# A change to a kernel

A Trainium2 kernel in Tile. Each change is traced through the code before it is run; then its result is given, and at the end why.

## The inputs

From the reference program:

~~~python
D_MODEL = 1024
BATCH = 1
SEQ = 256
DEPTH = 2
RET_HEADS = 4
RET_DK = 64
RET_DV = 128
RET_CHUNK = 128
ROPE_BASE = 10000.0
POOL_GROUPS = 4
POOL_DIM = 128
POOL_WINDOWS = (2, 4, 8, 16)
GDN_HEADS = 4
GDN_DK = 128
GDN_DV = 128
GDN_CONV = 4
GDN_CHUNK = 64
BRANCH_W = 512
N_BRANCH = 3
MOE_GROUPS = 4
MOE_EXPERTS_PER_GROUP = 4
MOE_TOP_K = 2
MOE_HIDDEN = 512
N_EXPERTS = MOE_GROUPS * MOE_EXPERTS_PER_GROUP
DEEPNORM_ALPHA = (2 * DEPTH) ** 0.25
DEEPNORM_BETA = (8 * DEPTH) ** -0.25
LN_EPS = 1e-5
RMS_EPS = 1e-6
IN_SIZES = (RET_HEADS * RET_DK, RET_HEADS * RET_DK, RET_HEADS * RET_DV, RET_HEADS * RET_DV,
            POOL_GROUPS * POOL_DIM,
            GDN_HEADS * GDN_DK, GDN_HEADS * GDN_DK, GDN_HEADS * GDN_DV, GDN_HEADS * GDN_DV,
            GDN_HEADS, GDN_HEADS,
            N_BRANCH * D_MODEL)
IN_COLS = sum(IN_SIZES)
kernel_name = "hybrid_retention_pool_gdn_hiermoe_deepnorm"
~~~

The reference program's inputs, by name, type and shape:

~~~text
x: float32 [1, 256, 1024]
w_in: float32 [2, 1024, 7176]
pool_w: float32 [2, 4, 128, 128]
pool_scale: float32 [2, 512]
conv_w: float32 [2, 4, 1536]
A_log: float32 [2, 4]
dt_bias: float32 [2, 4]
gdn_norm_w: float32 [2, 128]
w_branch: float32 [2, 3, 512, 1024]
w_out: float32 [2, 1024, 1024]
ln1_g: float32 [2, 1024]
ln1_b: float32 [2, 1024]
router_coarse_w: float32 [2, 1024, 4]
router_coarse_b: float32 [2, 4]
router_fine_w: float32 [2, 1024, 16]
router_fine_b: float32 [2, 16]
w_gate: float32 [2, 16, 1024, 512]
w_up: float32 [2, 16, 1024, 512]
w_down: float32 [2, 16, 512, 1024]
ln2_g: float32 [2, 1024]
ln2_b: float32 [2, 1024]
~~~

## The kernel

This version passes the check below. Parts that the changes do not touch are left out, as marked.

~~~python
import math
from contextlib import ExitStack
import numpy as np
import concourse.bass as bass
import concourse.tile as tile
from concourse import mybir
from concourse._compat import with_exitstack
F32 = mybir.dt.float32
F32R = mybir.dt.float32r
I32 = mybir.dt.int32
AF = mybir.ActivationFunctionType
ALU = mybir.AluOpType
AX = mybir.AxisListType
ET = mybir.EngineType
PSUM = bass.MemoryType.PSUM
P = 128
T = 256
D = 1024
DEPTH = 2
ALPHA = (2 * DEPTH) ** 0.25
LN_EPS = 1e-5
RMS_EPS = 1e-6
WINDOWS = (2, 4, 8, 16)
SLOTS = 32
NE = 16
PRE = 3
BIG = 1e30
COL = {"rqk": 0, "rv": 512, "rg": 1024, "pu": 1536, "gq": 2048, "gk": 2560, "gv": 3072, "gz": 3584,
       "ba": 4096, "gate": 4104}
CONST = {}
_at = 0
for _n, _w in (("ident", P), ("sel32", 32), ("sel4", 4), ("lt", P), ("maskd", P), ("mlev", 6 * P), ("tri", P), ("ones", P), ("iota", P),
               ("band", 4 * 256 + 4 * P), ("decay", 4 * 256), ("cos", 64), ("sin", 64), ("rank", 4), ("mhalf", 16)):
    CONST[_n] = (_at, _w)
    _at += _w
CONST_W = _at
def make_consts():
    c = np.zeros((P, CONST_W), np.float32)
    def put(name, a):
        o, w = CONST[name]
        c[:, o:o + w] = np.asarray(a, np.float64).reshape(P, w)
    j = np.arange(P)[:, None]
    i = np.arange(P)[None, :]
    causal = (j <= i) & (j // 64 == i // 64)
    put("ident", np.eye(P))
    put("lt", causal)
    put("maskd", np.where(causal, 0.0, -BIG))
    put("mlev", np.stack([(i // (2 * b) == j // (2 * b)) & ((i // b) % 2 == 1) & ((j // b) % 2 == 0)
                          for b in (1, 2, 4, 8, 16, 32)], 1))
    put("tri", j < i)
    put("ones", np.ones((P, P)))
    put("iota", np.broadcast_to(np.arange(P), (P, P)))
    t = np.arange(256)[None, :]
    band = []
    for w in WINDOWS:
        cnt = np.minimum(t + 1, w)
        band.append(((t - j >= 0) & (t - j < w)) / cnt - (t == j))
    band2 = [((i - j >= 0) & (i - j < w)) / w - (i == j) for w in WINDOWS]
    put("band", np.concatenate([np.concatenate(band, 1), np.concatenate(band2, 1)], 1))
    lg = np.log(1.0 - np.exp2(-5.0 - np.arange(4)))
    put("decay", np.stack([np.where(t >= j, np.exp(np.maximum(t - j, 0) * lg[h]), 0.0) for h in range(4)], 1) * 0.125)
    freq = (np.float32(10000.0) ** (-np.arange(32, dtype=np.float32) / np.float32(32))).astype(np.float32)
    ang = (np.arange(T, dtype=np.float32)[:, None] * freq[None, :]).astype(np.float32).astype(np.float64)
    ang = ang.reshape(2, P, 32).transpose(1, 0, 2)
    put("cos", np.cos(ang))
    put("sin", np.sin(ang))
    put("rank", np.broadcast_to(np.array([4.0, 3.0, 2.0, 1.0]), (P, 4)))
    put("mhalf", np.full((P, 16), -0.5))
    put("sel32", j % 32 == np.arange(32)[None, :])
    put("sel4", j == 32 * np.arange(4)[None, :])
    return c
@with_exitstack
def trunk(ctx: ExitStack, tc: tile.TileContext, x, w_in, pool_w, pool_scale, conv_w, A_log, dt_bias, gdn_norm_w,
          w_branch, w_out, ln1_g, ln1_b, rc_w, rc_b, rf_w, rf_b, w_gate, w_up, w_down, ln2_g, ln2_b, consts, out,
          dbg=None):
    nc = tc.nc
    dbg = dbg or {}
    cpool = ctx.enter_context(tc.tile_pool(name="cpool", bufs=1))
    pool = ctx.enter_context(tc.tile_pool(name="pool", bufs=1))
    pa = ctx.enter_context(tc.tile_pool(name="pa", bufs=4, space=PSUM))
    pt = ctx.enter_context(tc.tile_pool(name="pt", bufs=4, space=PSUM))
    uid = [0]
    def mk(shape, tag, dt=F32, bufs=1, pool_=None):
        uid[0] += 1
        return (pool_ or pool).tile(shape, dt, tag=tag, name=f"{tag}_{uid[0]}", bufs=bufs)
    def ps_a():
        return mk([P, 512], "a", bufs=4, pool_=pa)
    def ps_t():
        return mk([P, 512], "t", bufs=4, pool_=pt)
    def ps4():
        return ps_t().rearrange("p (h i) -> p h i", h=4)
    def ps2():
        return ps_t().rearrange("p (h i) -> p h i", h=2)
    def page(tag, dt=F32, bufs=1, n=1024):
        return mk([P, n], tag, dt, bufs)
    def h4(t):
        return t.rearrange("p (h i) -> p h i", h=4)
    def bh4(t):
        return t.rearrange("p (b h i) -> p b h i", b=2, h=4)
    def dump(name, ap):
        if name in dbg:
            nc.gpsimd.dma_start(dbg[name], ap)
    def small(tag, shape, dt=F32, bufs=1):
        return mk(shape, "s_" + tag, dt, bufs)
    xt = cpool.tile([P, 2, D], F32, name="xt")
    cst = cpool.tile([P, CONST_W], F32, name="cst")
    first_w = CONST["lt"][0]
    for b in range(2):
        nc.sync.dma_start(xt[:, b, :], x[0, b * P:(b + 1) * P, :])
        if b == 0:
            nc.sync.dma_start(cst[:, 0:first_w], consts[:, 0:first_w])
    def C(name):
        o, w = CONST[name]
        return cst[:, o:o + w]
    ident, lt, maskd, tri, ones = C("ident"), C("lt"), C("maskd"), C("tri"), C("ones")
    sel32, sel4 = C("sel32"), C("sel4")
    mlev = C("mlev").rearrange("p (l i) -> p l i", l=6)
    iota, rank = C("iota"), C("rank")
    band0 = C("band")[:, 0:1024].rearrange("p (g t) -> p g t", g=4)
    band1 = C("band")[:, 1024:1536].rearrange("p (g t) -> p g t", g=4)
    decay = C("decay").rearrange("p (h t) -> p h t", h=4)
    cosb = C("cos").rearrange("p (b f) -> p b f", b=2)
    sinb = C("sin").rearrange("p (b f) -> p b f", b=2)
    R = [mk([P, 2048], f"R{i}") for i in range(5)]
    Mb = [mk([P, 2048], f"M{i}") for i in range(8)]
    chan = cpool.tile([P, 104], F32, name="chan")
    def load_prep():
        nc.sync.dma_start(cst[:, first_w:], consts[:, first_w:])
        prep = page("zs", bufs=2, n=512)
        nc.sync.dma_start(prep[0:96, 0:P], conv_w.rearrange("l i (c p) -> (l i c) p", p=P))
        nc.sync.dma_start(prep[96:104, 0:P], pool_scale.rearrange("l (g p) -> (l g) p", p=P))
        pch = ps_t()
        nc.tensor.transpose(pch[:, 0:104], prep[0:104, 0:P], ident[0:104, 0:104])
        nc.vector.tensor_copy(chan, pch[:, 0:104])
    ring = list(R)
    def unit(src, cond=None):
        r = ring.pop(0)
        ring.append(r)
        view = r.rearrange("p (a b) -> p a b", a=src.shape[1])
        if cond is None:
            nc.sync.dma_start(view, src)
        else:
            nc.sync.dma_start(view, src, cond=cond)
        return view
    def rows(ap2):
        return ap2.rearrange("(p k) c -> p k c", p=P)
    def kp(ap2):
        return ap2.rearrange("(k p) c -> p k c", p=P)
    def rstd_of(src_var, n, eps, tag):
        ve = small(tag + "v", [P, n])
        nc.vector.tensor_scalar_add(ve, src_var, eps)
        r = small(tag, [P, n])
        nc.gpsimd.tensor_tensor(r, ve, C("mhalf")[:, 0:n], op=ALU.pow)
        return r
    def layer_norm(b, halves, g_bc, b_bc):
        st = small("lnst", [P, 2, 6], bufs=2)
        mv = small("lnmv", [P, 2], bufs=2)
        for c in range(2):
            nc.vector.bn_stats(st[:, c, :], halves[c])
        nc.vector.bn_aggr(mv, st)
        r = rstd_of(mv[:, 1:2], 1, LN_EPS, "lnr")
        for c in range(2):
            s = slice(512 * c, 512 * c + 512)
            nc.vector.scalar_tensor_tensor(xt[:, b, s], halves[c], mv[:, 0:1], g_bc[:, s], op0=ALU.subtract, op1=ALU.mult)
        for c in range(2):
            s = slice(512 * c, 512 * c + 512)
            nc.vector.scalar_tensor_tensor(xt[:, b, s], xt[:, b, s], r, b_bc[:, s], op0=ALU.mult, op1=ALU.add)
    def bcast(t, src, n):
        nc.gpsimd.dma_start(t[:, 0:n], src.to_broadcast([P, n]))
        return t[:, 0:n]
    def transpose_rows(src, b, evac):
        s = src.rearrange("p (c k) -> p k c", k=8)
        for q in range(2):
            p = ps4()
            for j in range(4):
                nc.tensor.transpose(p[:, j, :], s[:, 4 * q + j, :], ident)
            evac(p, slice(4 * q, 4 * q + 4), slice(b * P, (b + 1) * P))
    def split_evac(hi, lo):
        def f(p, ks, ts_):
            nc.scalar.copy(hi[:, ks, ts_], p)
            nc.vector.tensor_sub(lo[:, ks, ts_], p, hi[:, ks, ts_])
        return f
    def split_w(src):
        wh = mk([P, 1024], "wh", F32R, 3)
        wl = mk([P, 1024], "wl", F32R, 2)
        nc.scalar.copy(wh, src)
        nc.vector.tensor_sub(wl, src, wh)
        return wh, wl
    def mm3(acc, hi, lo, wh, wl, first, last):
        nc.tensor.matmul(acc, hi, wh, start=first, stop=False)
        nc.tensor.matmul(acc, lo, wh, start=False, stop=False)
        nc.tensor.matmul(acc, hi, wl, start=False, stop=last)
    def mh(t):
        return t[:, None, :].to_broadcast([P, 4, P])
    def flat(v):
        return v.rearrange("p a b -> p (a b)")
    tbs = [slice(0, P), slice(P, T)]
    for l in range(DEPTH):
# ... lines 199 to 202 left out
        def proj(c0):
            acc = [ps_a(), ps_a()]
            for hf in range(2):
                u = unit(rows(w_in[l])[:, 4 * hf:4 * hf + 4, c0:c0 + 512])
                for q in range(2):
                    wh, wl = split_w(flat(u[:, 2 * q:2 * q + 2, :]))
                    for kk in range(2):
                        k = 4 * hf + 2 * q + kk
                        s = slice(kk * 512, kk * 512 + 512)
                        for b in range(2):
                            mm3(acc[b], xh[:, k, tbs[b]], xl[:, k, tbs[b]], wh[:, s], wl[:, s], k == 0, k == 7)
            return acc
        def gdn_conv(which, ci, cv):
            acc = proj(COL[which])
            tok = page("tok", bufs=2).rearrange("p (b c) -> p b c", b=2)
            for b in range(2):
                nc.scalar.copy(tok[:, b, :], acc[b])
            if l == 0 and ci == 1:
                load_prep()
            for hp in range(2):
                p = ps2()
                for hh in range(2):
                    h = 2 * hp + hh
                    for b in range(2):
                        nc.tensor.transpose(p[:, hh, tbs[b]], tok[:, b, h * P:(h + 1) * P], ident)
                for hh in range(2):
                    h = 2 * hp + hh
                    def w(i):
                        c = l * 48 + i * 12 + ci * 4 + h
                        return chan[:, c:c + 1]
                    nc.scalar.activation(cv[:, h, :], p[:, hh, :], AF.Identity, scale=w(3))
                    for s in (1, 2, 3):
                        nc.vector.scalar_tensor_tensor(cv[:, h, s:], p[:, hh, 0:T - s], w(3 - s), cv[:, h, s:],
                                                       op0=ALU.mult, op1=ALU.add)
            nc.scalar.activation(flat(cv), flat(cv), AF.Silu)
            return cv
        K = gdn_conv("gk", 1, h4(Mb[0][:, 0:1024]))
        Q = gdn_conv("gq", 0, h4(Mb[0][:, 1024:2048]))
        V = gdn_conv("gv", 2, h4(Mb[5][:, 0:1024]))
        def sm(tag, shape=None):
            return small(tag, shape or [P, 2, 4])
        wba = sm("wba", [P, 8, 32])
        nc.vector.memset(wba, 0.0)
        nc.gpsimd.dma_start(wba[:, :, 0:8], rows(w_in[l])[:, :, COL["ba"]:COL["ba"] + 8])
        p = ps_t()
        for i in range(2):
            for xp, src in enumerate((xh, xl)):
                for j in range(4):
                    k = 4 * i + j
                    nc.tensor.matmul(p[32 * j:32 * j + 32, 0:T], wba[:, k, :], src[:, k, :].bitcast(F32),
                                     start=i == 0 and xp == 0, stop=i == 1 and xp == 1, tile_position=(0, 32 * j))
        part = page("t2", bufs=2, n=512)
        nc.scalar.copy(part[:, 0:T], p[:, 0:T])
        pba = ps_t()[:, 0:16].rearrange("p (b c) -> p b c", b=2)
        for b in range(2):
            nc.tensor.matmul(pba[:, b, :], part[:, tbs[b]], sel32[:, 0:8], start=True, stop=True)
        ea = bcast(sm("ea", [P, 4]), A_log[l:l + 1, :], 4)
        dtb = bcast(sm("dtb", [P, 4]), dt_bias[l:l + 1, :], 4)
        def bc2(t):
            return t[:, None, :].to_broadcast([P, 2, 4])
        beta, xa, nx, ex, sp, z2, g = (sm(n) for n in ("beta", "xa", "nx", "ex", "sp", "z2", "g"))
        nc.scalar.activation(ea, ea, AF.Exp)
        nc.scalar.activation(beta, pba[:, :, 0:4], AF.Exp, scale=-1.0)
# ... lines 266 to 292 left out
        for hh in range(2):
# ... lines 294 to 306 left out
        U, E = bh4(Mb[1][:, 0:1024]), bh4(Mb[1][:, 1024:2048])
# ... lines 308 to 388 left out
        WT = bh4(Mb[0][:, 0:1024])
        UU = U
# ... lines 391 to 400 left out
        GO = bh4(Mb[5][:, 0:1024])
# ... lines 402 to 442 left out
        def new_y():
            return mk([P, 4, T], "yh", F32R), mk([P, 4, T], "yl", F32R)
        def lift(r, yh, yl):
            gates = [page("tok", bufs=2) for b in range(2)]
            for half in range(2):
                acc = proj(COL["gate"] + r * 1024 + half * 512)
                for b in range(2):
                    nc.scalar.activation(gates[b][:, half * 512:half * 512 + 512], acc[b], AF.Sigmoid)
            acc = [[ps_a(), ps_a()], [ps_a(), ps_a()]]
            for hf in range(2):
                u = unit(kp(w_branch[l, r])[:, 2 * hf:2 * hf + 2, :])
                for kk in range(2):
                    k = 2 * hf + kk
                    wh, wl = split_w(u[:, kk, :])
                    for half in range(2):
                        s = slice(half * 512, half * 512 + 512)
                        for b in range(2):
                            mm3(acc[b][half], yh[:, k, tbs[b]], yl[:, k, tbs[b]], wh[:, s], wl[:, s], k == 0, k == 3)
            for b in range(2):
                first = mixed[b] is None
                if first:
                    mixed[b] = page(f"mix{b}")
                for half in range(2):
                    s = slice(half * 512, half * 512 + 512)
                    if first:
                        nc.vector.tensor_tensor(mixed[b][:, s], acc[b][half], gates[b][:, s], op=ALU.mult)
                    else:
                        nc.vector.tensor_tensor(gates[b][:, s], acc[b][half], gates[b][:, s], op=ALU.mult)
                        nc.vector.tensor_add(mixed[b][:, s], mixed[b][:, s], gates[b][:, s])
        def transpose_y(src, b, yh, yl):
            p = ps4()
            for h in range(4):
                nc.tensor.transpose(p[:, h, :], src[:, h, :], ident)
            nc.scalar.copy(yh[:, :, tbs[b]], p)
            nc.vector.tensor_sub(yl[:, :, tbs[b]], p, yh[:, :, tbs[b]])
# ... lines 478 to 502 left out
        for hh in range(2):
# ... lines 504 to 541 left out
        yh, yl = new_y()
        for q in range(2):
            p = ps2()
            for gg in range(2):
# ... lines 546 to 548 left out
                nc.tensor.matmul(p[:, gg, P:T], pu[:, 0, gs], band0[:, gi, P:T], start=True, stop=False)
                nc.tensor.matmul(p[:, gg, P:T], pu[:, 1, gs], band1[:, gi, :], start=False, stop=True)
            nc.vector.tensor_copy(pT[:, 2 * q:2 * q + 2, :], p)
            p = ps2()
            for gg in range(2):
                gi = 2 * q + gg
                nc.tensor.matmul(p[:, gg, :], pw[:, gi, :], pT[:, gi, :], start=True, stop=True)
            for gg in range(2):
                gi = 2 * q + gg
                psc = chan[:, 96 + 4 * l + gi:97 + 4 * l + gi]
                nc.scalar.activation(yh[:, gi, :], p[:, gg, :], AF.Identity, scale=psc)
                nc.vector.scalar_tensor_tensor(yl[:, gi, :], p[:, gg, :], psc, yh[:, gi, :],
                                               op0=ALU.mult, op1=ALU.subtract)
        lift(1, yh, yl)
        yh, yl = new_y()
        for b in range(2):
            transpose_y(ro[:, b], b, yh, yl)
        lift(0, yh, yl)
        acc = proj(COL["gz"])
        nwb = bcast(sm("nwb", [P, P]), gdn_norm_w[l:l + 1, :], P)
        nwz = Dm
        for b in range(2):
            nc.scalar.activation(nwz[:, b], h4(acc[b]), AF.Silu)
            nc.gpsimd.tensor_mul(nwz[:, b], nwz[:, b], mh(nwb))
            for h in range(4):
                nc.vector.scalar_tensor_tensor(GO[:, b, h, :], GO[:, b, h, :], orr[:, b, h:h + 1], nwz[:, b, h, :],
                                               op0=ALU.mult, op1=ALU.mult)
        yh, yl = new_y()
        for b in range(2):
            transpose_y(GO[:, b], b, yh, yl)
        lift(2, yh, yl)
        for b in range(2):
            dump(f"mixed{l}_{b}", mixed[b])
        mxh = mk([P, 8, T], "xh", F32R)
        mxl = mk([P, 8, T], "xl", F32R)
        for b in range(2):
            transpose_rows(mixed[b], b, split_evac(mxh, mxl))
        lng = bcast(page("tok", bufs=2), ln1_g[l:l + 1, :], D)
        lnb = bcast(page("tok", bufs=2), ln1_b[l:l + 1, :], D)
        acc = [[ps_a(), ps_a()], [ps_a(), ps_a()]]
        for u4 in range(4):
            u = unit(rows(w_out[l])[:, 2 * u4:2 * u4 + 2, :])
            ws = [split_w(u[:, kk, :]) for kk in range(2)]
            order = [(kk, b) for kk in range(2) for b in range(2)] if u4 < 3 else [(kk, b) for b in range(2) for kk in range(2)]
# ... lines 593 to 598 left out
        for b in range(2):
            for half in range(2):
                s = slice(half * 512, half * 512 + 512)
                nc.vector.scalar_tensor_tensor(xt[:, b, s], xt[:, b, s], ALPHA, acc[b][half], op0=ALU.mult, op1=ALU.add)
            layer_norm(b, [xt[:, b, 0:512], xt[:, b, 512:1024]], lng, lnb)
        dump(f"x1_{l}", xt)
        wr = small("wr", [P, 8, 32])
        nc.vector.memset(wr, 0.0)
        nc.gpsimd.dma_start(wr[:, :, 0:4], rows(rc_w[l]))
        nc.gpsimd.dma_start(wr[:, :, 4:20], rows(rf_w[l]))
        rb = small("rb", [P, 20])
        nc.gpsimd.dma_start(rb[:, 0:4], rc_b[l:l + 1, :].to_broadcast([P, 4]))
        nc.gpsimd.dma_start(rb[:, 4:20], rf_b[l:l + 1, :].to_broadcast([P, 16]))
        xT = mk([P, 8, T], "xh")
        def ev32(p, ks, ts_):
            nc.scalar.copy(xT[:, ks, ts_], p)
        for b in range(2):
            transpose_rows(xt[:, b, :], b, ev32)
        p = ps_t()
        for i in range(2):
            for j in range(4):
                k = 4 * i + j
                nc.tensor.matmul(p[32 * j:32 * j + 32, 0:T], wr[:, k, :], xT[:, k, :],
                                 start=i == 0, stop=i == 1, tile_position=(0, 32 * j))
        part = page("zs", bufs=2, n=512)
        nc.vector.tensor_copy(part[:, 0:T], p[:, 0:T])
        plg = ps_t()[:, 0:40].rearrange("p (b c) -> p b c", b=2)
        for b in range(2):
            nc.tensor.matmul(plg[:, b, :], part[:, tbs[b]], sel32[:, 0:20], start=True, stop=True)
        lg = small("lg", [P, 2, 20])
        nc.vector.tensor_tensor(lg, plg, rb[:, None, :].to_broadcast([P, 2, 20]), op=ALU.add)
        xth = [mk([P, D], "wh", F32R, 3) for b in range(2)]
        xtl = [mk([P, D], "wl", F32R, 2) for b in range(2)]
        for b in range(2):
            nc.scalar.copy(xth[b], xt[:, b, :])
            nc.gpsimd.tensor_sub(xtl[b], xt[:, b, :], xth[b])
        def first_max(eq, tag):
            v = small("fm_v", [P, 2, 4], bufs=2)
            nc.vector.tensor_tensor(v, eq, rank[:, None, :].to_broadcast([P, 2, 4]), op=ALU.mult)
            m = small("fm_m", [P, 2], bufs=2)
            nc.vector.tensor_reduce(m, v, axis=AX.X, op=ALU.max)
            o = small(tag, [P, 2, 4])
            nc.vector.tensor_tensor(o, v, m[:, :, None].to_broadcast([P, 2, 4]), op=ALU.is_equal)
            return o
        def b4(t):
            return t[:, :, None].to_broadcast([P, 2, 4])
        mx, cm, eq = small("mx", [P, 2]), small("cm", [P, 2, 4]), small("eq", [P, 2, 4])
        nc.vector.tensor_reduce(mx, lg[:, :, 0:4], axis=AX.X, op=ALU.max)
        nc.vector.tensor_sub(cm, lg[:, :, 0:4], b4(mx))
        nc.vector.tensor_single_scalar(eq, cm, 0.0, op=ALU.is_equal)
        ohg = first_max(eq, "ohg")
        fs, fsel = small("fs", [P, 2, 4, 4]), small("fsel", [P, 2, 4])
        og_b = ohg[:, :, :, None].to_broadcast([P, 2, 4, 4])
        nc.vector.tensor_tensor(fs, lg[:, :, 4:20].rearrange("p b (g e) -> p b g e", g=4), og_b, op=ALU.mult)
        nc.vector.tensor_reduce(fsel, fs.rearrange("p b g e -> p b e g"), axis=AX.X, op=ALU.add)
        mf = small("mf", [P, 2])
        nc.vector.tensor_reduce(mf, fsel, axis=AX.X, op=ALU.max)
        nc.vector.tensor_sub(fsel, fsel, b4(mf))
        nc.vector.tensor_single_scalar(eq, fsel, 0.0, op=ALU.is_equal)
        oh1 = first_max(eq, "oh1")
        f2, m2 = small("f2", [P, 2, 4]), small("m2", [P, 2])
        nc.vector.scalar_tensor_tensor(f2, oh1, -3e38, fsel, op0=ALU.mult, op1=ALU.add)
        nc.vector.tensor_reduce(m2, f2, axis=AX.X, op=ALU.max)
        nc.vector.tensor_tensor(eq, f2, b4(m2), op=ALU.is_equal)
        oh2 = first_max(eq, "oh2")
        hit = small("hit", [P, 2, 4])
        nc.vector.tensor_add(hit, oh1, oh2)
        sel = small("sel", [P, 2, 4, 4])
        nc.vector.tensor_tensor(sel, og_b, hit[:, :, None, :].to_broadcast([P, 2, 4, 4]), op=ALU.mult)
        sel = sel.rearrange("p b g e -> p b (g e)")
        pp = ps_t()[:, 0:48].rearrange("p (b c) -> p b c", b=3)
        nc.tensor.matmul(pp[:, 0, :], tri, sel[:, 0, :], start=True, stop=True)
        nc.tensor.matmul(pp[:, 1, :], ones, sel[:, 0, :], start=True, stop=False)
        nc.tensor.matmul(pp[:, 1, :], tri, sel[:, 1, :], start=False, stop=True)
        nc.tensor.matmul(pp[:, 2, :], ones, sel[:, 0, :], start=True, stop=False)
        nc.tensor.matmul(pp[:, 2, :], ones, sel[:, 1, :], start=False, stop=True)
        pos = small("pos", [P, 2, 16])
        nc.vector.scalar_tensor_tensor(pos, pp[:, 0:2, :], 1.0, sel, op0=ALU.add, op1=ALU.mult)
        nc.vector.tensor_scalar_add(pos, pos, -1.0)
        G = mk([P, 2, NE, SLOTS], "wh", F32R, 3)
        for b in range(2):
            nc.vector.tensor_tensor(G[:, b], pos[:, b, :, None].to_broadcast([P, NE, SLOTS]),
                                    iota[:, None, 0:SLOTS].to_broadcast([P, NE, SLOTS]), op=ALU.is_equal)
        cnt = small("cnt", [P, 16], I32)
        nc.vector.tensor_copy(cnt, pp[:, 2, :])
        acc = [[ps_a(), ps_a()], [ps_a(), ps_a()]]
        aid = small("aid", [P, P])
        nc.gpsimd.tensor_scalar_mul(aid, ident, ALPHA)
        for b in range(2):
            for half in range(2):
                nc.tensor.matmul(acc[b][half], aid, xt[:, b, half * 512:half * 512 + 512], start=True, stop=False)
        xg = [mk([P, 4, NE * SLOTS], "xl"), mk([P, 4, NE * SLOTS], "xh")]
        for k in range(8):
            p = ps_t()
# ... lines 693 to 698 left out
            else:
                nc.vector.tensor_copy(xg[k // 4][:, k % 4, :], p)
        ce, pg = small("ce", [P, 2, 4]), small("pg", [P, 2])
        e2, w1 = small("e2", [P, 2]), small("w1", [P, 2])
        nc.scalar.activation(ce, cm, AF.Exp)
        nc.scalar.activation(e2, m2, AF.Exp)
# ... lines 705 to 709 left out
        nc.vector.tensor_mul(e2, e2, w1)
        we = small("we", [P, 2, 4])
        nc.vector.tensor_tensor(we, oh1, b4(w1), op=ALU.mult)
        nc.vector.tensor_tensor(oh2, oh2, b4(e2), op=ALU.mult)
        nc.vector.tensor_add(we, we, oh2)
        comb = small("comb", [P, 2, 4, 4])
        nc.vector.tensor_tensor(comb, og_b, we[:, :, None, :].to_broadcast([P, 2, 4, 4]), op=ALU.mult)
        comb = comb.rearrange("p b g e -> p b (g e)")
        dump(f"comb{l}", comb)
        gwT = page("tok", bufs=2).rearrange("p (q t) -> p q t", q=4)
        Gw = []
        for b in range(2):
            t = page("t2", bufs=2, n=512)
            nc.gpsimd.tensor_tensor(t.rearrange("p (e s) -> p e s", e=NE), G[:, b].bitcast(F32),
                                    comb[:, b, :, None].to_broadcast([P, NE, SLOTS]), op=ALU.mult)
            Gw.append(t)
        for q in range(4):
            p = ps_t()
            for b in range(2):
                nc.tensor.transpose(p[:, tbs[b]], Gw[b][:, q * P:(q + 1) * P], ident)
            nc.scalar.copy(gwT[:, q, :], p[:, 0:T])
        def scatter(gT, y, last=False):
            for b in range(2):
                for half in range(2):
                    nc.tensor.matmul(acc[b][half], gT[:, tbs[b]], y[:, half * 512:half * 512 + 512], start=False, stop=last)
        def overflow(e, base, wg, wu, wd, split):
            gg = page("t2", bufs=2, n=512).rearrange("p (w b s) -> p w b s", w=2, b=2)
            for b in range(2):
                nc.vector.tensor_scalar(gg[:, 0, b, :], iota, float(base), pos[:, b, e:e + 1], op0=ALU.add, op1=ALU.is_equal)
                nc.vector.tensor_scalar_mul(gg[:, 1, b, :], gg[:, 0, b, :], comb[:, b, e:e + 1])
            if split:
                xo = [mk([P, 8, P], "yh", F32R), mk([P, 8, P], "yl", F32R)]
            else:
                xo = [mk([P, 8, P], "yh")]
            for q in range(2):
                p = ps4()
                for j in range(4):
                    for b in range(2):
                        nc.tensor.matmul(p[:, j, :], xt[:, b, :].rearrange("p (c k) -> p k c", k=8)[:, 4 * q + j, :],
                                         gg[:, 0, b, :], start=b == 0, stop=b == 1)
                nc.scalar.copy(xo[0][:, 4 * q:4 * q + 4, :], p)
                if split:
                    nc.vector.tensor_sub(xo[1][:, 4 * q:4 * q + 4, :], p, xo[0][:, 4 * q:4 * q + 4, :])
            pr = ps_t(), ps_t()
            for p, w in zip(pr, (wg, wu)):
                for hf in range(2):
                    for q in range(2):
                        if split:
                            wh, wl = split_w(flat(w[hf][:, 2 * q:2 * q + 2, :]))
                        for kk in range(2):
                            k = 4 * hf + 2 * q + kk
                            s = slice(kk * 512, kk * 512 + 512)
                            if split:
                                mm3(p, xo[0][:, k, :], xo[1][:, k, :], wh[:, s], wl[:, s], k == 0, k == 7)
                            else:
                                nc.tensor.matmul(p, xo[0][:, k, :], w[hf][:, 2 * q + kk, :], start=k == 0, stop=k == 7)
            goT = page("t2", bufs=2, n=512)
            p = ps_t()
            for b in range(2):
                nc.tensor.transpose(p[:, tbs[b]], gg[:, 1, b, :], ident)
            nc.scalar.copy(goT[:, 0:T], p[:, 0:T])
            ho = page("zs", bufs=2, n=512)
            nc.scalar.activation(ho, pr[0], AF.Silu)
            nc.vector.tensor_mul(ho, ho, pr[1])
            p = ps4()
            for k in range(4):
                nc.tensor.transpose(p[:, k, :], ho[:, k * P:(k + 1) * P], ident)
            if split:
                hoT = [mk([P, 4, P], "zs", F32R, 2), mk([P, 4, P], "t2", F32R, 2)]
                nc.scalar.copy(hoT[0], p)
                nc.vector.tensor_sub(hoT[1], p, hoT[0])
            else:
                hoT = [h4(page("zs", bufs=2, n=512))]
                nc.scalar.copy(hoT[0], p)
            yo = mk([P, D], "yh")
            py = ps_t(), ps_t()
            for k in range(4):
                wk = wd[k // 2][:, k % 2, :]
                if split:
                    wh, wl = split_w(wk)
                for half in range(2):
                    s = slice(half * 512, half * 512 + 512)
                    if split:
                        mm3(py[half], hoT[0][:, k, :], hoT[1][:, k, :], wh[:, s], wl[:, s], k == 0, k == 3)
                    else:
                        nc.tensor.matmul(py[half], hoT[0][:, k, :], wk[:, s], start=k == 0, stop=k == 3)
            nc.scalar.copy(yo[:, 0:512], py[0])
            nc.vector.tensor_copy(yo[:, 512:1024], py[1])
            scatter(goT, yo)
        ring[:] = [Mb[i] for i in (0, 1, 2, 3, 4, 7, 6, 5)] + ring
        state = {}
        def gate_up(e):
            cond = None
            if e >= PRE:
                cond = nc.sync.value_load(cnt[0:1, e:e + 1], min_val=0, max_val=T) > 0
            wg = [unit(rows(w_gate[l, e])[:, 4 * i:4 * i + 4, :], cond) for i in range(2)]
            wu = [unit(rows(w_up[l, e])[:, 4 * i:4 * i + 4, :], cond) for i in range(2)]
            wd = [unit(kp(w_down[l, e])[:, 2 * i:2 * i + 2, :], cond) for i in range(2)]
            es = slice(e * SLOTS, (e + 1) * SLOTS)
            p = ps_t()
            for k in range(8):
                for j, w in enumerate((wg, wg, wu, wu)):
                    c = (j % 2) * 256
                    nc.tensor.matmul(p[32 * j:32 * j + 32, 0:256], xg[k // 4][:, k % 4, es],
                                     w[k // 4][:, k % 4, c:c + 256], start=k == 0, stop=k == 7, tile_position=(0, 32 * j))
            hh = page("ul", bufs=2, n=512)
            nc.scalar.activation(hh[64:128, 0:256], p[0:64, 0:256], AF.Silu)
            nc.vector.tensor_mul(hh[64:128, 256:512], hh[64:128, 0:256], p[64:128, 0:256])
            state[e] = (wg, wu, wd, hh)
        ybuf = [None]
        def down(e):
            wg, wu, wd, hh = state.pop(e)
            p = ps_t()[:, 0:128].rearrange("p (c s) -> p c s", c=2)
            for c in range(2):
                nc.tensor.transpose(p[:, c, :], hh[64:128, 256 + c * P:256 + (c + 1) * P], ident[64:128, 64:128])
            hT = small("hT", [P, 2, 2, SLOTS], bufs=2)
            nc.vector.tensor_copy(hT, p.rearrange("p c (f s) -> p f c s", f=2))
            p = ps_t()
            for k in range(4):
                for j in range(4):
                    nc.tensor.matmul(p[32 * j:32 * j + 32, 0:256], hT[:, k // 2, k % 2, :],
                                     wd[k // 2][:, k % 2, 256 * j:256 * j + 256], start=k == 0, stop=k == 3,
                                     tile_position=(0, 32 * j))
            if e % 4 == 0:
                ybuf[0] = page(f"mix{e // 4 % 2}")
            y = ybuf[0]
            ys = slice(32 * (e % 4), 32 * (e % 4) + 32)
            for j in range(4):
                f = nc.scalar.copy if j % 2 else nc.vector.tensor_copy
                f(y[ys, 256 * j:256 * j + 256], p[32 * j:32 * j + 32, 0:256])
            n = nc.values_load(cnt[0:1, e:e + 1], engines=[ET.PE, ET.DVE, ET.Activation], min_val=0, max_val=T)
            with tc.If(n > SLOTS + P):
                overflow(e, SLOTS + P, wg, wu, wd, False)
            with tc.If(n > SLOTS):
                overflow(e, SLOTS, wg, wu, wd, True)
            if e % 4 == 3:
                scatter(gwT[:, e // 4, :], y, e == NE - 1)
        for e in range(NE + 1):
            if e < NE:
                gate_up(e)
            if e > 0:
                down(e - 1)
        ring[:] = [r for r in ring if any(r is x_ for x_ in R)]
        lng = bcast(page("tok", bufs=2), ln2_g[l:l + 1, :], D)
        lnb = bcast(page("mix0"), ln2_b[l:l + 1, :], D)
        for b in range(2):
            layer_norm(b, acc[b], lng, lnb)
        dump(f"x2_{l}", xt)
    for b in range(2):
        nc.sync.dma_start(out[0, b * P:(b + 1) * P, :], xt[:, b, :])
_INS = ["x", "w_in", "pool_w", "pool_scale", "conv_w", "A_log", "dt_bias", "gdn_norm_w", "w_branch", "w_out",
        "ln1_g", "ln1_b", "router_coarse_w", "router_coarse_b", "router_fine_w", "router_fine_b",
        "w_gate", "w_up", "w_down", "ln2_g", "ln2_b"]
_OUTS = [((1, T, D), "float32")]
def kernel(**inputs):
# ... lines 865 to 869 left out
    for name in _INS + ["consts"]:
        a = np.ascontiguousarray(inputs[name])
        arrays[f"in_{name}_dram"] = a
        args.append(nc.dram_tensor(f"in_{name}_dram", a.shape, mybir.dt.from_np(a.dtype), kind="ExternalInput").ap())
    for i, (shape, dtype) in enumerate(_OUTS):
        dt = mybir.dt.from_np(np.dtype(dtype))
        args.append(nc.dram_tensor(f"out_{i}_dram", shape, dt, kind="ExternalOutput").ap())
# ... lines 877 to 881 left out
~~~

## The check

Each version is built for the chip and then run in the instruction-level simulator with its race detector on. The run must end, and the outputs must be finite and agree with the reference within bounds. A version can fail by a data race, a semaphore race, a deadlock, NaN or inf, wrong values, a read of memory that it has not written, or a refusal by the build. The simulator fills memory that was never written with NaN and refuses most reads of bytes that still belong to an earlier tile. Tile gives a tile its slot at its first write; tiles of one tag take their slots in the order in which the code first writes them, while other ready work may be reordered; a deadlock over slots is found when the kernel is built. The race detector takes semaphore waits and drains, with what follows from them, as order. Queue order serves between TensorE's matmuls and transposes, except in the row-tile case below; on another engine it does not order a compute instruction's write after an earlier compute instruction's read, whatever the distance. It also counts as data races, when nothing orders them, two engines on one PSUM bank and 32-partition quadrant, reads included; two matmuls from different row tiles of one tiling mode into one bank and quadrant; and two Pool instructions in which different Q7 cores both read or both write the same 16 partitions, the cores being counted from each operand's start partition. A wait on an engine's compute instruction covers its earlier compute instructions. Most reads of SBUF or PSUM bytes last written under another tensor's name are refused, padding included.

## Change 1, to the kernel above

~~~diff
--- before.py
+++ after.py
@@ -27,13 +27,22 @@
 BIG = 1e30
 COL = {"rqk": 0, "rv": 512, "rg": 1024, "pu": 1536, "gq": 2048, "gk": 2560, "gv": 3072, "gz": 3584,
        "ba": 4096, "gate": 4104}
+GROUPS = (0, 2, 3, 1)
 CONST = {}
-_at = 0
-for _n, _w in (("ident", P), ("sel32", 32), ("sel4", 4), ("lt", P), ("maskd", P), ("mlev", 6 * P), ("tri", P), ("ones", P), ("iota", P),
-               ("band", 4 * 256 + 4 * P), ("decay", 4 * 256), ("cos", 64), ("sin", 64), ("rank", 4), ("mhalf", 16)):
-    CONST[_n] = (_at, _w)
-    _at += _w
-CONST_W = _at
+CONST_W = 0
+for _n, _w in (("ident", P), ("sel32", 32), ("sel4", 4), ("tri", P), ("ones", P), ("iota", P), ("rank", 4),
+               ("rankg", 4), ("mhalf", 16)):
+    CONST[_n] = (CONST_W, _w)
+    CONST_W += _w
+FIRST_W = CONST["tri"][0]
+DENSE_0 = CONST_W
+for _n, _w in (("lt", P), ("maskd", P), ("mlev", 6 * P), ("decay", 4 * 256)):
+    CONST[_n] = (CONST_W, _w)
+    CONST_W += _w
+DENSE_1 = CONST_W
+for _n, _w in (("band", 4 * 256 + 4 * P), ("cos", 64), ("sin", 64)):
+    CONST[_n] = (CONST_W, _w)
+    CONST_W += _w
 def make_consts():
     c = np.zeros((P, CONST_W), np.float32)
     def put(name, a):
@@ -65,6 +74,7 @@
     put("cos", np.cos(ang))
     put("sin", np.sin(ang))
     put("rank", np.broadcast_to(np.array([4.0, 3.0, 2.0, 1.0]), (P, 4)))
+    put("rankg", np.broadcast_to(4.0 - np.array(GROUPS), (P, 4)))
     put("mhalf", np.full((P, 16), -0.5))
     put("sel32", j % 32 == np.arange(32)[None, :])
     put("sel4", j == 32 * np.arange(4)[None, :])
@@ -103,29 +113,32 @@
     def small(tag, shape, dt=F32, bufs=1):
         return mk(shape, "s_" + tag, dt, bufs)
     xt = cpool.tile([P, 2, D], F32, name="xt")
-    cst = cpool.tile([P, CONST_W], F32, name="cst")
-    first_w = CONST["lt"][0]
+    cst = cpool.tile([P, DENSE_0], F32, name="cst")
     for b in range(2):
         nc.sync.dma_start(xt[:, b, :], x[0, b * P:(b + 1) * P, :])
         if b == 0:
-            nc.sync.dma_start(cst[:, 0:first_w], consts[:, 0:first_w])
+            nc.sync.dma_start(cst[:, 0:FIRST_W], consts[:, 0:FIRST_W])
+    R = [mk([P, 2048], f"R{i}") for i in range(5)]
+    Mb = [mk([P, 2048], f"M{i}") for i in range(10)]
     def C(name):
         o, w = CONST[name]
-        return cst[:, o:o + w]
+        if o < DENSE_0:
+            return cst[:, o:o + w]
+        if o < DENSE_1:
+            return Mb[8][:, o - DENSE_0:o - DENSE_0 + w]
+        return Mb[9][:, o - DENSE_1:o - DENSE_1 + w]
     ident, lt, maskd, tri, ones = C("ident"), C("lt"), C("maskd"), C("tri"), C("ones")
     sel32, sel4 = C("sel32"), C("sel4")
     mlev = C("mlev").rearrange("p (l i) -> p l i", l=6)
-    iota, rank = C("iota"), C("rank")
+    iota = C("iota")
     band0 = C("band")[:, 0:1024].rearrange("p (g t) -> p g t", g=4)
     band1 = C("band")[:, 1024:1536].rearrange("p (g t) -> p g t", g=4)
     decay = C("decay").rearrange("p (h t) -> p h t", h=4)
     cosb = C("cos").rearrange("p (b f) -> p b f", b=2)
     sinb = C("sin").rearrange("p (b f) -> p b f", b=2)
-    R = [mk([P, 2048], f"R{i}") for i in range(5)]
-    Mb = [mk([P, 2048], f"M{i}") for i in range(8)]
     chan = cpool.tile([P, 104], F32, name="chan")
     def load_prep():
-        nc.sync.dma_start(cst[:, first_w:], consts[:, first_w:])
+        nc.sync.dma_start(cst[:, FIRST_W:], consts[:, FIRST_W:DENSE_0])
         prep = page("zs", bufs=2, n=512)
         nc.sync.dma_start(prep[0:96, 0:P], conv_w.rearrange("l i (c p) -> (l i c) p", p=P))
         nc.sync.dma_start(prep[96:104, 0:P], pool_scale.rearrange("l (g p) -> (l g) p", p=P))
@@ -219,6 +232,9 @@
                 nc.scalar.copy(tok[:, b, :], acc[b])
             if l == 0 and ci == 1:
                 load_prep()
+            if ci == 2:
+                nc.sync.dma_start(Mb[8][:, 0:DENSE_1 - DENSE_0], consts[:, DENSE_0:DENSE_1])
+                nc.sync.dma_start(Mb[9][:, 0:CONST_W - DENSE_1], consts[:, DENSE_1:CONST_W])
             for hp in range(2):
                 p = ps2()
                 for hh in range(2):
@@ -241,7 +257,7 @@
         V = gdn_conv("gv", 2, h4(Mb[5][:, 0:1024]))
         def sm(tag, shape=None):
             return small(tag, shape or [P, 2, 4])
-        wba = sm("wba", [P, 8, 32])
+        wba = sm("wsm", [P, 8, 32])
         nc.vector.memset(wba, 0.0)
         nc.gpsimd.dma_start(wba[:, :, 0:8], rows(w_in[l])[:, :, COL["ba"]:COL["ba"] + 8])
         p = ps_t()
@@ -565,7 +581,7 @@
             transpose_y(ro[:, b], b, yh, yl)
         lift(0, yh, yl)
         acc = proj(COL["gz"])
-        nwb = bcast(sm("nwb", [P, P]), gdn_norm_w[l:l + 1, :], P)
+        nwb = bcast(sm("row", [P, P]), gdn_norm_w[l:l + 1, :], P)
         nwz = Dm
         for b in range(2):
             nc.scalar.activation(nwz[:, b], h4(acc[b]), AF.Silu)
@@ -602,13 +618,15 @@
                 nc.vector.scalar_tensor_tensor(xt[:, b, s], xt[:, b, s], ALPHA, acc[b][half], op0=ALU.mult, op1=ALU.add)
             layer_norm(b, [xt[:, b, 0:512], xt[:, b, 512:1024]], lng, lnb)
         dump(f"x1_{l}", xt)
-        wr = small("wr", [P, 8, 32])
+        wr = small("wsm", [P, 8, 32])
         nc.vector.memset(wr, 0.0)
-        nc.gpsimd.dma_start(wr[:, :, 0:4], rows(rc_w[l]))
-        nc.gpsimd.dma_start(wr[:, :, 4:20], rows(rf_w[l]))
         rb = small("rb", [P, 20])
-        nc.gpsimd.dma_start(rb[:, 0:4], rc_b[l:l + 1, :].to_broadcast([P, 4]))
-        nc.gpsimd.dma_start(rb[:, 4:20], rf_b[l:l + 1, :].to_broadcast([P, 16]))
+        for at, g, n in ((0, 0, 1), (1, 2, 2), (3, 1, 1)):
+            nc.gpsimd.dma_start(wr[:, :, at:at + n], rows(rc_w[l])[:, :, g:g + n])
+            nc.gpsimd.dma_start(wr[:, :, 4 + 4 * at:4 + 4 * (at + n)], rows(rf_w[l])[:, :, 4 * g:4 * (g + n)])
+            nc.gpsimd.dma_start(rb[:, at:at + n], rc_b[l:l + 1, g:g + n].to_broadcast([P, n]))
+            nc.gpsimd.dma_start(rb[:, 4 + 4 * at:4 + 4 * (at + n)],
+                                rf_b[l:l + 1, 4 * g:4 * (g + n)].to_broadcast([P, 4 * n]))
         xT = mk([P, 8, T], "xh")
         def ev32(p, ks, ts_):
             nc.scalar.copy(xT[:, ks, ts_], p)
@@ -632,7 +650,7 @@
         for b in range(2):
             nc.scalar.copy(xth[b], xt[:, b, :])
             nc.gpsimd.tensor_sub(xtl[b], xt[:, b, :], xth[b])
-        def first_max(eq, tag):
+        def first_max(eq, tag, rank):
             v = small("fm_v", [P, 2, 4], bufs=2)
             nc.vector.tensor_tensor(v, eq, rank[:, None, :].to_broadcast([P, 2, 4]), op=ALU.mult)
             m = small("fm_m", [P, 2], bufs=2)
@@ -646,7 +664,7 @@
         nc.vector.tensor_reduce(mx, lg[:, :, 0:4], axis=AX.X, op=ALU.max)
         nc.vector.tensor_sub(cm, lg[:, :, 0:4], b4(mx))
         nc.vector.tensor_single_scalar(eq, cm, 0.0, op=ALU.is_equal)
-        ohg = first_max(eq, "ohg")
+        ohg = first_max(eq, "ohg", C("rankg"))
         fs, fsel = small("fs", [P, 2, 4, 4]), small("fsel", [P, 2, 4])
         og_b = ohg[:, :, :, None].to_broadcast([P, 2, 4, 4])
         nc.vector.tensor_tensor(fs, lg[:, :, 4:20].rearrange("p b (g e) -> p b g e", g=4), og_b, op=ALU.mult)
@@ -655,17 +673,18 @@
         nc.vector.tensor_reduce(mf, fsel, axis=AX.X, op=ALU.max)
         nc.vector.tensor_sub(fsel, fsel, b4(mf))
         nc.vector.tensor_single_scalar(eq, fsel, 0.0, op=ALU.is_equal)
-        oh1 = first_max(eq, "oh1")
+        oh1 = first_max(eq, "oh1", C("rank"))
         f2, m2 = small("f2", [P, 2, 4]), small("m2", [P, 2])
         nc.vector.scalar_tensor_tensor(f2, oh1, -3e38, fsel, op0=ALU.mult, op1=ALU.add)
         nc.vector.tensor_reduce(m2, f2, axis=AX.X, op=ALU.max)
         nc.vector.tensor_tensor(eq, f2, b4(m2), op=ALU.is_equal)
-        oh2 = first_max(eq, "oh2")
+        oh2 = first_max(eq, "oh2", C("rank"))
         hit = small("hit", [P, 2, 4])
         nc.vector.tensor_add(hit, oh1, oh2)
         sel = small("sel", [P, 2, 4, 4])
-        nc.vector.tensor_tensor(sel, og_b, hit[:, :, None, :].to_broadcast([P, 2, 4, 4]), op=ALU.mult)
-        sel = sel.rearrange("p b g e -> p b (g e)")
+        og_r = ohg[:, :, None, :].to_broadcast([P, 2, 4, 4])
+        nc.vector.tensor_tensor(sel, og_r, hit[:, :, :, None].to_broadcast([P, 2, 4, 4]), op=ALU.mult)
+        sel = sel.rearrange("p b e g -> p b (e g)")
         pp = ps_t()[:, 0:48].rearrange("p (b c) -> p b c", b=3)
         nc.tensor.matmul(pp[:, 0, :], tri, sel[:, 0, :], start=True, stop=True)
         nc.tensor.matmul(pp[:, 1, :], ones, sel[:, 0, :], start=True, stop=False)
@@ -682,7 +701,7 @@
         cnt = small("cnt", [P, 16], I32)
         nc.vector.tensor_copy(cnt, pp[:, 2, :])
         acc = [[ps_a(), ps_a()], [ps_a(), ps_a()]]
-        aid = small("aid", [P, P])
+        aid = small("row", [P, P])
         nc.gpsimd.tensor_scalar_mul(aid, ident, ALPHA)
         for b in range(2):
             for half in range(2):
@@ -713,8 +732,8 @@
         nc.vector.tensor_tensor(oh2, oh2, b4(e2), op=ALU.mult)
         nc.vector.tensor_add(we, we, oh2)
         comb = small("comb", [P, 2, 4, 4])
-        nc.vector.tensor_tensor(comb, og_b, we[:, :, None, :].to_broadcast([P, 2, 4, 4]), op=ALU.mult)
-        comb = comb.rearrange("p b g e -> p b (g e)")
+        nc.vector.tensor_tensor(comb, og_r, we[:, :, :, None].to_broadcast([P, 2, 4, 4]), op=ALU.mult)
+        comb = comb.rearrange("p b e g -> p b (e g)")
         dump(f"comb{l}", comb)
         gwT = page("tok", bufs=2).rearrange("p (q t) -> p q t", q=4)
         Gw = []
@@ -732,11 +751,13 @@
             for b in range(2):
                 for half in range(2):
                     nc.tensor.matmul(acc[b][half], gT[:, tbs[b]], y[:, half * 512:half * 512 + 512], start=False, stop=last)
-        def overflow(e, base, wg, wu, wd, split):
-            gg = page("t2", bufs=2, n=512).rearrange("p (w b s) -> p w b s", w=2, b=2)
+        def picks(e, base, tag):
+            gg = page(tag, bufs=2, n=512).rearrange("p (w b s) -> p w b s", w=2, b=2)
             for b in range(2):
                 nc.vector.tensor_scalar(gg[:, 0, b, :], iota, float(base), pos[:, b, e:e + 1], op0=ALU.add, op1=ALU.is_equal)
                 nc.vector.tensor_scalar_mul(gg[:, 1, b, :], gg[:, 0, b, :], comb[:, b, e:e + 1])
+            return gg
+        def overflow(gg, wg, wu, wd, split):
             if split:
                 xo = [mk([P, 8, P], "yh", F32R), mk([P, 8, P], "yl", F32R)]
             else:
@@ -763,7 +784,7 @@
                                 mm3(p, xo[0][:, k, :], xo[1][:, k, :], wh[:, s], wl[:, s], k == 0, k == 7)
                             else:
                                 nc.tensor.matmul(p, xo[0][:, k, :], w[hf][:, 2 * q + kk, :], start=k == 0, stop=k == 7)
-            goT = page("t2", bufs=2, n=512)
+            goT = mk([P, T], "yl")
             p = ps_t()
             for b in range(2):
                 nc.tensor.transpose(p[:, tbs[b]], gg[:, 1, b, :], ident)
@@ -775,7 +796,7 @@
             for k in range(4):
                 nc.tensor.transpose(p[:, k, :], ho[:, k * P:(k + 1) * P], ident)
             if split:
-                hoT = [mk([P, 4, P], "zs", F32R, 2), mk([P, 4, P], "t2", F32R, 2)]
+                hoT = [mk([P, 4, P], "zs", F32R, 2), mk([P, 4, P], "ul", F32R, 2)]
                 nc.scalar.copy(hoT[0], p)
                 nc.vector.tensor_sub(hoT[1], p, hoT[0])
             else:
@@ -796,15 +817,16 @@
             nc.scalar.copy(yo[:, 0:512], py[0])
             nc.vector.tensor_copy(yo[:, 512:1024], py[1])
             scatter(goT, yo)
-        ring[:] = [Mb[i] for i in (0, 1, 2, 3, 4, 7, 6, 5)] + ring
+        ring[:] = [Mb[i] for i in (0, 1, 2, 3, 4, 8, 7, 9, 6, 5)] + ring
         state = {}
         def gate_up(e):
             cond = None
             if e >= PRE:
                 cond = nc.sync.value_load(cnt[0:1, e:e + 1], min_val=0, max_val=T) > 0
-            wg = [unit(rows(w_gate[l, e])[:, 4 * i:4 * i + 4, :], cond) for i in range(2)]
-            wu = [unit(rows(w_up[l, e])[:, 4 * i:4 * i + 4, :], cond) for i in range(2)]
-            wd = [unit(kp(w_down[l, e])[:, 2 * i:2 * i + 2, :], cond) for i in range(2)]
+            we_ = GROUPS[e % 4] * 4 + e // 4
+            wg = [unit(rows(w_gate[l, we_])[:, 4 * i:4 * i + 4, :], cond) for i in range(2)]
+            wu = [unit(rows(w_up[l, we_])[:, 4 * i:4 * i + 4, :], cond) for i in range(2)]
+            wd = [unit(kp(w_down[l, we_])[:, 2 * i:2 * i + 2, :], cond) for i in range(2)]
             es = slice(e * SLOTS, (e + 1) * SLOTS)
             p = ps_t()
             for k in range(8):
@@ -815,10 +837,10 @@
             hh = page("ul", bufs=2, n=512)
             nc.scalar.activation(hh[64:128, 0:256], p[0:64, 0:256], AF.Silu)
             nc.vector.tensor_mul(hh[64:128, 256:512], hh[64:128, 0:256], p[64:128, 0:256])
-            state[e] = (wg, wu, wd, hh)
+            state[e] = (wg, wu, wd, hh, picks(e, SLOTS, "t2"))
         ybuf = [None]
         def down(e):
-            wg, wu, wd, hh = state.pop(e)
+            wg, wu, wd, hh, gg = state.pop(e)
             p = ps_t()[:, 0:128].rearrange("p (c s) -> p c s", c=2)
             for c in range(2):
                 nc.tensor.transpose(p[:, c, :], hh[64:128, 256 + c * P:256 + (c + 1) * P], ident[64:128, 64:128])
@@ -839,9 +861,9 @@
                 f(y[ys, 256 * j:256 * j + 256], p[32 * j:32 * j + 32, 0:256])
             n = nc.values_load(cnt[0:1, e:e + 1], engines=[ET.PE, ET.DVE, ET.Activation], min_val=0, max_val=T)
             with tc.If(n > SLOTS + P):
-                overflow(e, SLOTS + P, wg, wu, wd, False)
+                overflow(picks(e, SLOTS + P, "zs"), wg, wu, wd, False)
             with tc.If(n > SLOTS):
-                overflow(e, SLOTS, wg, wu, wd, True)
+                overflow(gg, wg, wu, wd, True)
             if e % 4 == 3:
                 scatter(gwT[:, e // 4, :], y, e == NE - 1)
         for e in range(NE + 1):
~~~

### Trace

1. The diff, hunk by hunk.
 - Constant table: `CONST` is reordered and split at `DENSE_0` and `DENSE_1`; `GROUPS = (0, 2, 3, 1)` and `rankg` are new.
 - `cst` shrinks to `[P, DENSE_0]`; `Mb` grows from 8 to 10 pages; `C()` sends names to `cst`, `Mb[8]` or `Mb[9]`.
 - `load_prep` loads only the rest of `cst`; at `ci == 2` of each layer two sync DMAs fill `Mb[8]` and `Mb[9]`.
 - `wba`/`wr` share tag `s_wsm`; `nwb`/`aid` share `s_row`.
 - Router weights and biases load in permuted group order, by six gpsimd DMAs into `wr` and six into `rb`.
 - `first_max` takes its rank; `sel` and `comb` become (e g) instead of (g e).
 - `picks` is split out of `overflow` and runs in `gate_up` with tag `t2`; the second overflow uses `zs`; `goT` moves to `yl`, `hoT[1]` to `ul`.
 - The expert ring gains `Mb[8]`, `Mb[9]`; weights are indexed by `we_`.

2. Constant offsets. ident 128, sel32 32, sel4 4 give `FIRST_W` = 164. Adding 3 × 128, rank 4, rankg 4, mhalf 16 gives `DENSE_0` = 572. The dense part is 128 + 128 + 768 + 1024 = 2048, exactly the width of `Mb[8]`. The last part is 1536 + 128 = 1664, below the 2048 of `Mb[9]`. Source and destination widths of the four DMAs match: 164, 408, 2048, 1664.

3. Are any dense constants read before their load? The calls run `gk`, `gq`, `gv`; the load sits in `gv`, and the printed conv code reads only `ident`, `chan`, `tok`. The readers of `lt`, `maskd`, `mlev`, `decay` and `cosb` lie in left-out lines, with `band0` printed much later; lines 199 to 202, left out, precede `proj`. The next printed block comes after `V`. `mhalf`, `tri`, `iota` and the ranks are in `cst`, filled by `load_prep` at the first conv of layer 0. Nothing printed reads early.

4. Are the constants overwritten while needed? Ring use of `Mb[8]` begins at the expert loop. That loop reads `ident`, `iota`, and after it `C("mhalf")`; all are in `cst`. Layer 1 reloads both pages at its own `ci == 2`. They are single tiles, so Tile sees the layer-0 weight reads before that DMA as WAR dependences.

5. Space. `cst` falls from 4280 floats (17120 B) to 572 (2288 B, 2304 padded to 32): −14816. Two pages add 16384. `s_wsm` saves 1024, `s_row` 512. Net growth is 32 B. The moved tiles (`goT` 1024 B in a 4096 B slot, `hoT[1]` 2048 B in 2048 B) enlarge no tag. The whole total cannot be formed, as tags may be left out; growth of 32 B is small.

6. Ring initialization. The ring now has 10 + 5 = 15 pages. A conditional load that is skipped leaves old bytes in a page, and the matmuls still read them. Experts 0, 1, 2 load unconditionally (`PRE = 3`): 18 units, at least 15, so every page, the tail of `Mb[9]` included, holds finite weights before the first skippable load. For an empty expert `xg` is zero, hence a zero product. Two experts in flight need 12 pages of 15. This closes.

7. Router permutation. The triples (at, g, n) = (0,0,1), (1,2,2), (3,1,1) put groups 0; 2, 3; 1 in positions 0 to 3, equal to `GROUPS`. Fine columns: 4:8 from 0:4, 8:16 from 8:16, 16:20 from 4:8. All of 0:20 is written in both `wr` and `rb`. The destination slices do not overlap. The one-column pieces have an innermost run of one 4-byte element, slow but likely a legal copy on the Pool queue: the Trainium skill's DMA page only calls small descriptors slow.

8. Ties. `rankg` = 4 − (0,2,3,1) = (4,2,1,3): distinct, positive, largest for the lowest true group. `v` equals its maximum in one place only. Within-group ranks stay `rank`. The first-index choice is kept.

9. Index of an expert. `sel[b,e,g]` = `ohg[g]` · `hit[e]` through `og_r` and `hit[:, :, :, None]`, flattened to e·4 + g. So flat index 0 is group position 0, inner 0: `we_` = 0. Index 6: position 2, inner 1: `we_` = 3·4 + 1 = 13. Index 15: position 3, inner 3: `we_` = 1·4 + 3 = 7. `comb` uses the same order, and `fs` still pairs `og_b` with (g e) logits, correct for `lg`. `cnt`, `pos`, `G`, `gwT`, `y` all run on the flat index. `we` the tile and `we_` the integer do not clash.

10. Can `t2` with two slots deadlock? First writes: `Gw[0]`, `Gw[1]`, then gg_0, gg_1, and so on. gg_0 and gg_1 wait for the transposes of `Gw`, which need nothing later. gate_up(1) writes gg_1, then down(0) reads gg_0; gate_up(2) writes gg_2 in gg_0's slot after down(0). At e = 15, gg_15 follows gg_13, finished in down(13). No other `t2` tile is left inside `overflow`, since `goT` and `hoT[1]` moved away.

11. `ul`: in down(e−1) the live tiles are hh_{e−1}, whose last readers are the two transposes at its top, and hh_e. `hoT[1]` takes the slot of hh_{e−1}; hh_{e+1} follows after the `py` matmuls. Two slots suffice. `hh` reads only rows 64 to 127, all written under its own name.

12. `zs` in the unsplit overflow: gg, `ho`, `hoT` on two slots. `hoT` can take gg's slot; gg's last read, the transposes for `goT`, stands before `ho`. `yl` with one slot: `goT` waits for `xo[1]`, whose readers, the gate and up matmuls, come earlier in code and need no `goT`. No cycle forms.

13. Same-engine reuse. On Pool, `tensor_mul` reads `nwb`, later `tensor_scalar_mul` writes `aid` in the same bytes; queue order would not order that. DVE's multiply of `GO` waits for that `nwz`, DVE later writes `xt`, and Pool's `tensor_sub(xtl[b], ...)` waits for `xt` before `aid`. If the scheduler moved `aid` earlier, the release of `nwb` still depends on its accessors. On DVE, gg_e's own read by `tensor_scalar_mul` precedes the write of gg_{e+2}; between them PE waits for DVE's `hT` copy and DVE's `y` copy waits for PE. For `s_wsm`, `wr`'s memset waits for PE's reads of `wba`.

14. Operands. `picks` now always runs, on DVE, with `pos` and `comb` finished before the loop; all operands are SBUF starting at partition 0. PE reads `gg` inside the `If` after a DVE write outside it, a dependence Tile tracks like that on `xt`. No PSUM access changes.

15. Forecast. No fault followed. The riskiest new access is the weight matmul on `Mb[8]`/`Mb[9]` when a conditional load is skipped; `PRE = 3` with 18 units over 15 pages closes it. What stays open is the tight SBUF total and left-out readers of the dense constants. A pass is expected.

Verdict before the run: it passes the check (chance of passing: 84 in 100).

### Result

The version passed the check.

## Why change 1 passed

A near version deadlocked:

~~~text
DeadlockException: Deadlock detected!
Tile s_row_1848_10485 (needed by I-10486, InstTensorScalarPtr from kernel.py::705) is waiting for a slot of tag 's_row' of pool 'pool' (bufs=1); all of that tag's slots are held by s_row_1731_9912.
Tile s_wsm_1806_10362 (needed by I-10363, InstMemset from kernel.py::622) is waiting for a slot of tag 's_wsm' of pool 'pool' (bufs=1); all of that tag's slots are held by s_wsm_1469_8427.
Tile t2_476_2708 (needed by I-2707, BassTileConditionalBlock from kernel.py::863) is waiting for a slot of tag 't2' of pool 'pool' (bufs=2); all of that tag's slots are held by t2_468_2616, t2_471_2663.
[cut]
~~~

From that version to this one:

~~~diff
--- before.py
+++ after.py
@@ -752,6 +752,6 @@
                 for half in range(2):
                     nc.tensor.matmul(acc[b][half], gT[:, tbs[b]], y[:, half * 512:half * 512 + 512], start=False, stop=last)
-        def picks(e, base):
-            gg = page("t2", bufs=2, n=512).rearrange("p (w b s) -> p w b s", w=2, b=2)
+        def picks(e, base, tag):
+            gg = page(tag, bufs=2, n=512).rearrange("p (w b s) -> p w b s", w=2, b=2)
             for b in range(2):
                 nc.vector.tensor_scalar(gg[:, 0, b, :], iota, float(base), pos[:, b, e:e + 1], op0=ALU.add, op1=ALU.is_equal)
@@ -838,5 +838,5 @@
             nc.scalar.activation(hh[64:128, 0:256], p[0:64, 0:256], AF.Silu)
             nc.vector.tensor_mul(hh[64:128, 256:512], hh[64:128, 0:256], p[64:128, 0:256])
-            state[e] = (wg, wu, wd, hh, picks(e, SLOTS))
+            state[e] = (wg, wu, wd, hh, picks(e, SLOTS, "t2"))
         ybuf = [None]
         def down(e):
@@ -862,5 +862,5 @@
             n = nc.values_load(cnt[0:1, e:e + 1], engines=[ET.PE, ET.DVE, ET.Activation], min_val=0, max_val=T)
             with tc.If(n > SLOTS + P):
-                overflow(picks(e, SLOTS + P), wg, wu, wd, False)
+                overflow(picks(e, SLOTS + P, "zs"), wg, wu, wd, False)
             with tc.If(n > SLOTS):
                 overflow(gg, wg, wu, wd, True)
~~~

The place most easily broken is the early `picks` in `gate_up`. `gate_up(1)` runs before `down(0)`, so the selections of experts 0 and 1 are both alive, and they fill both slots of `t2`. The selection of expert 0 is released only after `overflow(gg, wg, wu, wd, True)`.

The `tc.If(n > SLOTS + P)` block comes before that read and needs a selection of its own. In the near version it also took `t2`. The message names exactly this: `t2_476_2708`, needed by a `BassTileConditionalBlock`, waits while `t2_468_2616` and `t2_471_2663` hold the tag. Those holders are likely the selections of experts 0 and 1. The block waits for a slot that only a later block frees, so the build stops. The `s_row` and `s_wsm` entries are likely consequences.

Here `picks(e, SLOTS + P, "zs")` puts the third selection in the other tag. Its last reads, the transposes for `goT`, stand before `ho`, so `hoT` can take its slot, and `zs` with two slots is enough. `goT` in `yl` and `hoT[1]` in `ul` leave `t2` with no other tile in `overflow`.

The rule, that a tile waits while earlier tiles hold all of its tag's slots, comes from the message.

On a chip. No chip run of this version is shown, and a pass in the simulator leaves that open.

The trace in hindsight. Steps 10 and 12 decided it: 10 counts the two live `t2` selections, and 12 shows `zs` carrying the third. Step 15 ranked a different access as riskiest, the skipped load. Step 14 is false: "`picks` now always runs". Only the `SLOTS` call in `gate_up` does; the `SLOTS + P` call stays inside `tc.If`. The other recounts hold: 572, 2048 and 1664 columns, 32 B net growth, 18 units over 15 pages.

Step 3 rests on left-out readers of the dense constants, step 5 on a total that cannot be formed, and step 6 on left-out lines for a zero `xg`. The build settles step 5; the pass settles the other two for the simulated input only.

To carry over. When a tile is made earlier and kept live across a software-pipelined loop, count its copies still live when a conditional block starts plus every tile of that tag first written inside that block, against `bufs`.
